# A change to a kernel

A Trainium2 kernel in raw Bass. Each change is traced through the code before it is run; then its result is given, and at the end why.

## The inputs

From the reference program:

~~~python
D_MODEL = 1024
BATCH = 1
SEQ = 1024
DEPTH = 1
DEC_BATCH = 1
DEC_SEQ = 32
PAST_LEN = 512
CHUNK = 64
HEAD_DIM = 64
FOX_HEADS = 8
SWA_HEADS = 8
SWA_KV_HEADS = 2
SWA_GROUP = SWA_HEADS // SWA_KV_HEADS
WINDOW = 128
WIN_CHUNKS = WINDOW // CHUNK
NUM_BUCKETS = 32
MAX_DISTANCE = 128
D_FF = 2816
CONV_W = 3
Q_BLOCK = 128
RMS_EPS = 1e-6
FORGET_BIAS_INIT = 3.0
FOX_W = FOX_HEADS * HEAD_DIM
SWA_W = SWA_HEADS * HEAD_DIM
SWA_KV_W = SWA_KV_HEADS * HEAD_DIM
IN_W = 3 * FOX_W + FOX_HEADS + SWA_W + 2 * SWA_KV_W + 2 * D_MODEL
SCALE = HEAD_DIM ** -0.5
kernel_name = 'hybrid_fox_swa_convffn_stream'
_drawn_inputs = setup_inputs
def setup_inputs(seed: int = 0) -> dict:
    key = jax.random.key(seed)
    ks = jax.random.split(key, 24)
    def nrm(k, shape, scale):
        return jax.random.normal(k, shape, jnp.float32) * scale
    return {
        'x_prompt': nrm(ks[0], (BATCH, SEQ, D_MODEL), 1.0),
        'x_sample': nrm(ks[1], (DEC_BATCH, DEC_SEQ, D_MODEL), 1.0),
        'cache_fox_k': nrm(ks[2], (DEPTH, DEC_BATCH, PAST_LEN, FOX_HEADS, HEAD_DIM), 1.0),
        'cache_fox_v': nrm(ks[3], (DEPTH, DEC_BATCH, PAST_LEN, FOX_HEADS, HEAD_DIM), 1.0),
        'cache_fox_logf': jax.nn.log_sigmoid(FORGET_BIAS_INIT + nrm(ks[4], (DEPTH, DEC_BATCH, PAST_LEN, FOX_HEADS), 1.0)),
        'cache_swa_k': nrm(ks[5], (DEPTH, DEC_BATCH, WINDOW, SWA_KV_HEADS, HEAD_DIM), 1.0),
        'cache_swa_v': nrm(ks[6], (DEPTH, DEC_BATCH, WINDOW, SWA_KV_HEADS, HEAD_DIM), 1.0),
        'state_ffn_conv': nrm(ks[7], (DEPTH, DEC_BATCH, CONV_W - 1, D_FF), 1.0),
        'rel_bias': nrm(ks[8], (NUM_BUCKETS, SWA_HEADS), 0.5),
        'norm_mix_pre': 1.0 + nrm(ks[9], (DEPTH, D_MODEL), 0.05),
        'norm_mix_post': 1.0 + nrm(ks[10], (DEPTH, D_MODEL), 0.05),
        'norm_ffn_pre': 1.0 + nrm(ks[11], (DEPTH, D_MODEL), 0.05),
        'norm_ffn_post': 1.0 + nrm(ks[12], (DEPTH, D_MODEL), 0.05),
        'w_in': nrm(ks[13], (DEPTH, D_MODEL, IN_W), D_MODEL ** -0.5),
        'fox_f_bias': FORGET_BIAS_INIT + nrm(ks[14], (DEPTH, FOX_HEADS), 0.5),
        'swa_sinks': nrm(ks[15], (DEPTH, SWA_HEADS), 0.5),
        'w_proj_fox': nrm(ks[16], (DEPTH, FOX_W, D_MODEL), FOX_W ** -0.5),
        'w_proj_swa': nrm(ks[17], (DEPTH, SWA_W, D_MODEL), SWA_W ** -0.5),
        'w_o': nrm(ks[18], (DEPTH, D_MODEL, D_MODEL), D_MODEL ** -0.5),
        'w_up': nrm(ks[19], (DEPTH, D_MODEL, 2 * D_FF), D_MODEL ** -0.5),
        'conv_w': nrm(ks[20], (DEPTH, CONV_W, D_FF), CONV_W ** -0.5),
        'conv_b': nrm(ks[21], (DEPTH, D_FF), 0.02),
        'w_down': nrm(ks[22], (DEPTH, D_FF, D_MODEL), D_FF ** -0.5),
    }
def setup_inputs(seed=0):
    import zlib
    import numpy as np
    out = dict(_drawn_inputs(seed))
    spreads = {}
    factors = {'swa_sinks': 8.0, 'conv_b': 4.812}
    for name, (base, spread) in spreads.items():
        noise = np.random.default_rng([zlib.crc32(name.encode()), seed]).standard_normal(out[name].shape)
        drawn = base * np.exp(spread * noise) if base else spread * noise
        out[name] = jnp.asarray(drawn.astype(out[name].dtype))
    for name, factor in factors.items():
        out[name] = (out[name] * factor).astype(out[name].dtype)
    return out
~~~

## The kernel

This version passes the check below. Parts that the changes do not touch are left out, as marked.

~~~python
import numpy as np
import concourse.bass as bass
from concourse import mybir
F32 = mybir.dt.float32
F32R = mybir.dt.float32r
ALU = mybir.AluOpType
ACT = mybir.ActivationFunctionType
AX = mybir.AxisListType
P = 128
D = 1024
KT = D // P
SEQ, DEC, PAST, WIN = 1024, 32, 512, 128
TOK = SEQ + DEC
NT = SEQ // P
HD = 64
HEADS = 8
PAIRS = HEADS // 2
# ... lines 18 to 21 left out
SCALE = HD ** -0.5
CH = TOK // 3
# ... lines 24 to 33 left out
SLABS = [("f", 0)]
for pair in range(PAIRS):
    if pair == 0:
        SLABS += [("fk", 0), ("fv", 0), ("fq", 0)]
    gate = 2 * pair + (pair > 0)
# ... lines 39 to 49 left out
SLAB = {name: n for n, name in enumerate(SLABS)}
# ... lines 51 to 56 left out
NRAW, NSPL = 2, 3
HB = TOK // 2
CB = HB // 2
# ... lines 60 to 62 left out
GAP = 2
# ... lines 64 to 66 left out
NOP, NRA, NRB, NIN = 4, 5, 6, 10
# ... lines 68 to 99 left out
def program(nc, x_prompt, x_sample, cache_fox_k, cache_fox_v, cache_fox_logf, cache_swa_k, cache_swa_v,
# ... lines 101 to 110 left out
    at = [(nc.sbuf_base + 63) // 64 * 64]
# ... lines 112 to 123 left out
    qs, _ = place("qs", [P, 2 * PAIRS, DEC])
# ... lines 125 to 127 left out
    raw, _ = place("raw", [P, NRAW, KT, P])
    ring_h, _ = place("ring_h", [P, NSPL, KT, P], F32R)
    ring_l, _ = place("ring_l", [P, NSPL, KT, P], F32R)
# ... lines 131 to 138 left out
    ktn, o2 = place("ktn", [P, TOK], offset=o_oth)
    vqn, o2 = place("vqn", [P, TOK], offset=o2 + 4 * TOK)
# ... lines 141 to 146 left out
    qsw, o_qf = place("qsw", [P, 4, SEQ], F32R)
# ... lines 148 to 202 left out
    wo = [place(f"wo{k}", [P, 2, D], F32R, offset=R1 + 8 * D * k)[0] for k in range(KT - 1)]
# ... lines 204 to 288 left out
    assert o2 + 4 * BLOCK <= o_t1f
# ... lines 290 to 298 left out
    bank = [nc.alloc_psum_tensor(f"bank{i}", [P, 512], F32) for i in range(8)]
    ident = cst[:, 0:P]
    sem = nc.alloc_semaphore
# ... lines 302 to 304 left out
    raw_in = [sem(f"raw_in{i}") for i in range(NRAW)]
    slab_split = sem("slab_split")
    x_in = [sem(f"x_in{i}") for i in range(NT + 1)]
    chunk_full = sem("chunk_full")
    freed_dve = sem("freed_dve")
# ... lines 310 to 326 left out
    hi_done = sem("hi_done")
    q_ready = sem("q_ready")
# ... lines 329 to 348 left out
    smp_cum = sem("smp_cum")
    gm_in = [sem("gm_in0"), sem("gm_in1")]
    gm2_in = [sem(f"gm2_in{i}") for i in range(4)]
    sig_done = sem("sig_done")
    m_ready = sem("m_ready")
    mf_out = [sem("mf_out0"), sem("mf_out1")]
# ... lines 355 to 360 stand in the diff
    mix_sq = sem("mix_sq")
    mix_free = sem("mix_free")
    x1_ready = sem("x1_ready")
    x1_out = [sem("x1_out0"), sem("x1_out1")]
    xt_in = [sem("xt_in0"), sem("xt_in1")]
    g_in = [sem("g_in0"), sem("g_in1")]
# ... lines 367 to 412 left out
    class Order:
        def __init__(self, eng, s):
            self.eng, self.s, self.v = eng, s, 0
        def link(self, ins):
            ins.then_inc(self.s, 1)
            self.v = self.v + 1
            self.eng.wait_ge(self.s, self.v)
        def mark(self, ins):
            ins.then_inc(self.s, 1)
# ... lines 422 to 428 left out
    def product_done(f, name, c):
        return len(PLAIN_ORDER) * PLAIN + 14 * (f - PLAIN) + 2 * PRODUCTS.index(name) + c + 1
# ... lines 431 to 488 left out
    def slab_chunks(n):
        return {"wf": 6, "ws": 6, "wo": 0}.get(SLABS[n][0], 3)
    first_chunk = [0]
    for n in range(S_FFN):
        first_chunk.append(first_chunk[-1] + slab_chunks(n))
    early = [(0, 0), (1, 0), (2, 0), (0, 1), (0, 2), (1, 1), (1, 2), (2, 1), (2, 2)]
    def position(n, c):
        return early.index((n, c)) if n < 3 else first_chunk[n] + c
    def slab_end(n):
        return max(position(n, c) for c in range(3)) + 1 if n < 3 else first_chunk[n + 1]
    owner = []
    for n in range(S_FFN):
        owner += ["act" if SLABS[n][0] == "gate" else "dve"] * slab_chunks(n)
    CHUNKS = len(owner)
    reads = {w: [sum(o == w for o in owner[:i]) for i in range(CHUNKS + 1)] for w in ("act", "dve")}
    freed = {"act": freed_act, "dve": freed_dve}
# ... lines 505 to 511 left out
    def fillers(p, s):
        if p == 0:
            i = s + 1
        elif p == 1:
            i = s - 1
        elif s in (-1, 3) or s > NU + 2:
# ... lines 518 to 523 left out
    SW_STEPS = 2 * NT + 4
    SW_CHUNKS = [(n, c) for n in range(SLAB["sq", 2], SLAB["gate", 15] + 1) for c in range(3)]
    SW_COUNT = [2 if s == NT else 1 for s in range(SW_STEPS)]
    assert sum(SW_COUNT) == len(SW_CHUNKS)
    def sw_fillers(s):
        i = sum(SW_COUNT[:s])
        return SW_CHUNKS[i:i + SW_COUNT[s]] if s >= 0 else []
# ... lines 531 to 546 left out
                at_unit.append(ti0)
                ti0 += len(halves(*UNITS[(s - 1) % NU][1:]))
    T_SMP = ti0
    row_turns = {i + k for pair_rows in at_row.values() for i in pair_rows for k in range(3)}
    T_SWA = T_SMP + 8 + 4
    SW_T = [(0 if qb else 1) for qb in range(NT)]
# ... lines 553 to 559 stand in the diff
    T_KW = SW_TI[KW_STEP - 1] - 1
    T_MIX = SW_TI[-1]
    S_FOX = PAIRS * PIECES
    S_SMP = S_FOX
    S_SW = S_SMP + 4
    U_SMP = PAIRS * NU
# ... lines 566 to 579 left out
    def cols(w, c, width=P):
        return w[:, :, c:c + width]
    def slab_source(n):
        name, i = SLABS[n]
        if name in ("wf", "ws"):
            w = w_proj_fox if name == "wf" else w_proj_swa
            return w[0].rearrange("(k p) c -> p k c", p=P)[:, :, 2 * P * i:2 * P * i + 2 * P]
        if name == "wo":
            return w_o[0][P * i:P * i + P, :]
        starts = dict(f=C_FF, fq=C_FQ, fk=C_FK, fv=C_FV, sq=C_SQ, sk=C_SK, sv=C_SV, gate=C_GA)
        if name == "gate" and i >= KT:
            return cols(win, C_GB + P * (i - KT))
        return cols(win, starts[name] + P * i)
    def raw_slot(n, like):
        r = raw[:, n % NRAW]
# ... lines 595 to 598 left out
    def kind(n):
        return "proj" if slab_chunks(n) == 6 else ("row" if SLABS[n][0] == "wo" else "col")
# ... lines 601 to 610 left out
    FW, FLOW = 64, 32
# ... lines 612 to 618 left out
    with nc.Block() as block:
        def flat(slot):
            return slot.rearrange("p k c -> p (k c)")
        @block.sync
        def _(sp):
            def load(n, count_expr, dst, src):
                sp.wait_ge(slab_split, count_expr)
                sp.dma_start(dst, src).then_inc(raw_in[n % NRAW], 16)
            def slab_load(n):
                wait(sp, slab_split, n - NRAW + 1)
                dst, src = raw_slot(n, kind(n)), slab_source(n)
                if n == S_F:
                    dst, src = dst[:, :, 0:FW], src[:, :, 0:FW]
                sp.dma_start(dst, src).then_inc(raw_in[n % NRAW], 16)
# ... lines 633 to 650 left out
            with nc.allow_non_contiguous_dma(reason="a few numbers"):
                for dst, src in loads:
                    sp.dma_start(dst, src).then_inc(setup_in, 16)
# ... lines 654 to 656 left out
            def up_load(f, j):
                n = S_FFN + 2 * f + j
                if f == 0:
                    sp.wait_ge(slab_split, n - NRAW + 1)
                elif f - 1 < PLAIN:
                    sp.wait_ge(slab_split, n - NRAW + 1)
                else:
                    sp.wait_ge(w_ready, blocks_made(f - 1, ("P2", "P4")[j]))
                sp.dma_start(raw[:, n % NRAW], cols(wup, j * FF + f * P)).then_inc(raw_in[n % NRAW], 16)
# ... lines 666 to 668 left out
            def down_load(name, x, k):
# ... lines 670 to 684 left out
                if name == "P1":
                    wait_room(sp, "raw_u" if k == 0 else "raw_v" if k == 1 else "P1" if k < 6 else "P6" if k < 10 else "P2")
                    dst = (a11 if x == "A" else w1)[k]
                elif x == "A21":
                    wait_room(sp, "P5" if k < 8 else "P3")
                    dst = a21[k]
                elif x == "A22":
                    wait_room(sp, "P4" if k < 8 else "P3")
                    dst = a22[k]
                elif x == "A":
                    j = HK * RING_A.index(name) + k
                    dst = ra[j % NRA]
# ... lines 697 to 701 left out
                else:
                    j = HK * RING_B.index(name) + k
                    dst = rb[j % NRB]
# ... lines 705 to 712 left out
                sp.dma_start(dst[:, :], src).then_inc(k_in[i % NIN], 16)
# ... lines 714 to 765 left out
        def weight_block(f, name):
            n = S_FFN + 2 * f
            ru, rv = flat(raw[:, n % NRAW]), flat(raw[:, (n + 1) % NRAW])
# ... lines 769 to 771 left out
        def slot(name):
# ... lines 773 to 775 left out
            return tuple(w[:, i // 2, 4 * (i % 2):4 * (i % 2) + 4, :] for w in (ring_h, ring_l))
        @block.gpsimd
        def _(pool):
            order = Order(pool, pool_seq)
            order.link(nc.gpsimd.memset(zero, 0.0))
            order.link(nc.gpsimd.memset(power, -0.5))
            def split(src, high, low):
                order.link(nc.gpsimd.tensor_tensor(high, src, zero.to_broadcast(list(src.shape)), ALU.add))
# ... lines 784 to 789 stand in the diff
                nc.gpsimd.tensor_tensor(stat[0:r, inv:inv + 1], stat[0:r, inv:inv + 1], power[0:r, :], ALU.pow
                                        ).then_inc(scale_ready, 1)
            def mix_scales(t):
                pool.wait_ge(mix_mean, t + 1)
                row_scale(rows(t), 5, 2)
                pool.wait_ge(mix_sq, 3 * t + 3)
                row_scale(rows(t), 12, 8)
            def pre_scales(tiles):
                for t in tiles:
                    pool.wait_ge(pre_sq, t + 1)
# ... lines 800 to 808 stand in the diff
                        high, src = ring_h[:, n, :, 0:FLOW], raw[:, n, :, 0:FLOW]
                        order.link(nc.gpsimd.tensor_tensor(high, src, zero.rearrange("p (k c) -> p k c", c=1)
                                                           .to_broadcast([P, KT, FLOW]), ALU.add))
                        nc.gpsimd.tensor_tensor(ring_h[:, n, :, FLOW:FLOW + HEADS], src[:, :, 0:HEADS],
                                                high[:, :, 0:HEADS].bitcast(F32), ALU.subtract).then_inc(slab_split, 1)
                    else:
# ... lines 815 to 817 left out
                else:
                    pool.wait_ge(wo_high, k + 1)
                    if k == KT - 1:
                        for e in range(2):
                            pool.wait_ge(m_sum, 3 * KT - 3 + e)
                            cols_e = slice(512 * e, 512 * e + 512)
                            nc.gpsimd.tensor_tensor(wo_last_l[e][:, :], flat(raw[:, n % NRAW])[:, cols_e],
                                                    wo_last_h[:, cols_e].bitcast(F32), ALU.subtract
                                                    ).then_inc(slab_split if e else wo_half, 1)
                        continue
                    nc.gpsimd.tensor_tensor(wo[k][:, 1, :], flat(raw[:, n % NRAW]), wo[k][:, 0, :].bitcast(F32),
                                            ALU.subtract).then_inc(slab_split, 1)
            for t in range(NT + 1):
                mix_scales(t)
                if t % 2 and t // 2 < 2:
                    n = S_FFN + t // 2
                    pool.wait_ge(raw_in[n % NRAW], 16 * (n // NRAW + 1))
                    pool.wait_ge(chunk_full, CHUNKS)
                    ring_split(n)
            def plain_slabs(f):
                for j in range(2):
                    n = S_FFN + 2 * f + j
                    pool.wait_ge(raw_in[n % NRAW], 16 * (n // NRAW + 1))
                    if n - NSPL >= S_FFN:
                        g, i = divmod(n - NSPL - S_FFN, 2)
                        pool.wait_ge(up_full, plain_done(g, (6, 7)[i]))
                    else:
                        pool.wait_ge(chunk_full, CHUNKS)
                    ring_split(n)
            def weight_sums(f):
                n = S_FFN + 2 * f
                for i in range(2):
                    pool.wait_ge(raw_in[(n + i) % NRAW], 16 * ((n + i) // NRAW + 1))
                ru, rv = flat(raw[:, n % NRAW]), flat(raw[:, (n + 1) % NRAW])
                order.link(nc.gpsimd.tensor_tensor(sw4[:, 0, :], rv[:, 0:512], rv[:, 512:1024], ALU.add))
                order.link(nc.gpsimd.tensor_tensor(sw4[:, 1, :], sw4[:, 0, :], ru[:, 0:512], ALU.subtract))
# ... lines 854 to 903 left out
        def _(pe):
# ... lines 905 to 912 left out
            def dense_chunk(n, c, k_tiles=KT, xh=ht_h, xl=ht_l, col=0, q=None):
                q = position(n, c) if q is None else q
                pe.wait_ge(slab_split, n + 1)
# ... lines 916 to 923 left out
                mm.then_inc(chunk_full, 1)
# ... lines 925 to 933 left out
            def dense_half(n, c, i):
                q = position(n, c)
                if i == 0:
                    pe.wait_ge(slab_split, n + 1)
# ... lines 938 to 942 left out
                if i:
                    mm.then_inc(chunk_full, 1)
            def forget_dense(c):
                q = position(S_F, c)
                pe.wait_ge(slab_split, S_F + 1)
# ... lines 948 to 954 left out
                mm.then_inc(chunk_full, 1)
# ... lines 956 to 1031 left out
            pe.wait_ge(freed_dve, reads["dve"][slab_end(SLAB["fk", 0])])
# ... lines 1033 to 1035 left out
            for p in range(PAIRS):
                for s in range(NU + 4 if p == LAST else NU):
# ... lines 1038 to 1046 left out
                    if p == 0 and s == 0:
                        pe.wait_ge(freed_dve, reads["dve"][slab_end(SLAB["fv", 0])])
                        row_tiles(vqn)
                    if s == K_ROWS[p]:
                        pe.wait_ge(freed_dve, reads["dve"][first_chunk[VALUES[p + 1]]])
                        row_tiles(ktn)
                    if s == V_ROWS[p]:
                        pe.wait_ge(freed_dve, reads["dve"][first_chunk[QUERIES[p + 1]]])
# ... lines 1055 to 1148 left out
            for s in range(SW_STEPS):
                if s == SMP_J:
                    sample_scores()
                elif s < len(SWU):
                    if s in Q_FIRST:
                        pe.wait_ge(q_ready, Q_FIRST[s])
# ... lines 1155 to 1169 left out
            for i in range(3 * KT):
# ... lines 1171 to 1174 left out
                pe.wait_ge(slab_split, n + 1)
                if i == 1:
                    pe.wait_ge(freed_act, reads["act"][first_chunk[S_WS]])
                    pe.wait_ge(freed_dve, reads["dve"][first_chunk[S_WS]])
# ... lines 1179 to 1183 left out
                mm.then_inc(chunk_full, 1)
# ... lines 1185 to 1190 left out
            for t in range(NT + 1):
                r = rows(t)
                pe.wait_ge(m_ready, M_FOX + 3 * (KT - 1) + min(2, (P * t + r - 1) // CH) + 1)
                if t == 1:
                    pe.wait_ge(m_ready, M_FOX + 3 * KT)
                for e in range(2):
                    wait(pe, mix_free, 2 * t + e - 5)
                    cols_e = slice(512 * e, 512 * e + 512)
                    for k in range(KT):
# ... lines 1200 to 1202 left out
                        elif t == 0 and (e == 0 or last):
                            pe.wait_ge(slab_split, SLAB["wo", k] + 1)
# ... lines 1205 to 1211 left out
            def plain_products(f):
                for i, (kind_, t, c) in enumerate(PLAIN_ORDER):
# ... lines 1214 to 1227 left out
                    pe.wait_ge(slab_split, n + 1)
# ... lines 1229 to 1358 left out
        def _(act):
            order = Order(act, act_seq)
            cp = ACT.Copy
            def copy(out, in_, scale=1.0):
                return nc.scalar.activation(out, in_, cp, scale=scale)
            act.dma_start(gbc[:, :], norm_mix_pre.to_broadcast([P, D])).then_inc(gbc_in, 16)
            act.dma_start(cst[:, :], consts).then_inc(ident_in, 16)
            def highs(i, outs):
                act.wait_ge(t_full, i + 1)
                for k, (o, b) in enumerate(outs(tbank(i))):
                    ins = copy(o, b)
                    if k == len(outs(tbank(i))) - 1:
                        ins.then_inc(t_high, 1)
# ... lines 1372 to 1376 left out
            def forget_lows(c):
                q = position(S_F, c)
                act.wait_ge(chunk_full, q + 1)
                copy(ls1[:, CH * c:CH * c + CH], bank[q % 3][FLOW:FLOW + HEADS, 0:CH]).then_inc(forget_low, 1)
# ... lines 1381 to 1399 left out
            def fold_low(v, w):
                act.wait_ge(pv_full, v + 1)
                wait(act, pv_free, v)
                copy(otmp[0:HD, 0:w], bank[7][HD:P, 0:w]).then_inc(pv_low, 1)
            def gate_store(i, c):
                j = 3 * i + c
                q = first_chunk[SLAB["gate", i]] + c
                act.wait_ge(chunk_full, q + 1)
                wait(act, gate_out[j % 2], 16 * (j // 2))
                copy(gst[:, j % 2, :], bank[q % 3][:, 0:CH]).then_inc(freed_act, 1)
                act.wait_ge(freed_act, reads["act"][q + 1])
                act.dma_start(d_gate[i][:, CH * c:CH * c + CH], gst[:, j % 2, :]).then_inc(gate_out[j % 2], 16)
            def query_highs(n, c, q_out, h0, sample):
                t0, w, d = split_tokens(c)
                q = first_chunk[n] + c
                act.wait_ge(chunk_full, q + 1)
# ... lines 1416 to 1419 left out
                copy(q_out[HD:P, h0 + 1, t0:t0 + w], b[HD:P, 0:w], SCALE).then_inc(hi_done, 1)
# ... lines 1421 to 1441 left out
            def head_keys(p, h, half):
                act.wait_ge(freed_dve, reads["dve"][slab_end(KEYS[p])])
                wait(act, s_full, (p - 1) * PIECES + BEFORE[HEAD_U * (h + 1)])
                ins = copy(kh[HD * half:HD * half + HD, h, :], ktn[HD * h:HD * h + HD, 0:SEQ])
                if half:
                    ins.then_inc(khi, 1)
            def head_queries(p, h):
                act.wait_ge(freed_dve, reads["dve"][first_chunk[QUERIES[p]] + 3])
# ... lines 1450 to 1453 left out
                copy(qf[HD * h:HD * h + HD, h, :], q[HD * h:HD * h + HD, 0:SEQ], SCALE).then_inc(qhi, 1)
            def head_values(p, h):
                act.wait_ge(kv_rows, 2 * p + 2)
                wait(act, pv_full, (p - 1) * V_PAIR + V_PAIR // 2 * (h + 1))
                copy(vhl[:, :, h, 0:HD], rowsn[:, 0:NT, HD * h:HD * h + HD]).then_inc(vhi, 1)
            def out_high(i):
                act.wait_ge(pv_free, V_PAIR * (i + 1))
                copy(ot_h[:, i, 0:SEQ], ot32[:, i, 0:SEQ]).then_inc(ot_high, 1)
            def sw_out_high(i):
                act.wait_ge(pv_free, V_SW + (NT if i < 2 else len(SWU)))
                copy(ot_h[:, i, 0:SEQ], ot32[:, i, 0:SEQ]).then_inc(ot_high, 1)
# ... lines 1465 to 1569 left out
            for c in range(3):
                query_highs(SLAB["sq", 1], c, qsw, 2, qs[:, PAIRS + 1, :])
# ... lines 1572 to 1582 left out
            for s in range(2):
                act.wait_ge(mf_out[s], 64)
            for dst, cache, new in ((kwn, cache_swa_k, sk_s), (vwn, cache_swa_v, sv_s)):
                act.dma_start(dst[:, 0, :], cache[0, 0].rearrange("t h d -> t (h d)")).then_inc(smp_in, 16)
                act.dma_start(dst[0:DEC, 1, :], new[0, 0, WIN - DEC:].rearrange("t h d -> t (h d)")).then_inc(smp_in, 16)
            for h in range(4):
# ... lines 1589 to 1605 stand in the diff
                    for k in range(sw_turns(j)):
                        highs(SW_TI[j] + k, lambda b: [(ptw_h[:, k, :], b[:, :])])
                if s >= 3 and SWU[s - 3]:
                    fold_low(V_SW + s - 3, 512)
                if s == SMP_J:
                    act.wait_ge(mx_ready, U_SW + SMP_J + 1)
# ... lines 1612 to 1615 left out
                elif s < len(SWU):
# ... lines 1617 to 1621 left out
                        x = p4[:, qb % 2, h, 0:w]
                        nc.scalar.activation(x, x, ACT.Exp, bias=att[:, 8 + a + h:9 + a + h],
                                             accum_out=att[:, 24 + a + h:25 + a + h])
                    nc.scalar.activation(att[:, 32 + a:36 + a], att[:, 16 + a:20 + a], ACT.Exp).then_inc(exp_done, 1)
                if s in SW_QUERIES:
                    sw_query_highs(*SW_QUERIES[s])
# ... lines 1628 to 1633 stand in the diff
                if s == NT + 5:
                    sw_out_high(1)
            for i in (2, 3):
                sw_out_high(i)
            for n, c in sw_fillers(SW_STEPS - 1):
                gate_store(SLABS[n][1], c)
            def gate_load2(i):
                j, c = divmod(i, 3)
                sl = slice(CH * c, CH * c + CH)
# ... lines 1643 to 1645 left out
            def merge_high(i):
                j, c = divmod(i, 3)
                act.wait_ge(m_sum, i + 1)
                copy(m_h[:, j, CH * c:CH * c + CH], merge_bank(i)[:, 0:CH]).then_inc(mh_done, 1)
            W_HIGHS = [1, 3, 5, 9, 12, 15, 18, 21]
            def out_weight_high(k):
                n = SLAB["wo", k]
                act.wait_ge(raw_in[n % NRAW], 16 * (n // NRAW + 1))
                high = wo_last_h[:, :] if k == KT - 1 else wo[k][:, 0, :]
                copy(high, flat(raw[:, n % NRAW])).then_inc(wo_high, 1)
            for s in range(2):
                act.wait_ge(gate_out[s], 16 * (23 - s))
            act.wait_ge(chunk_full, first_chunk[S_WS])
# ... lines 1659 to 1661 left out
            for i in range(3 * KT):
# ... lines 1663 to 1671 left out
                if i in W_HIGHS:
                    out_weight_high(W_HIGHS.index(i))
            merge_high(3 * KT - 1)
            act.wait_ge(chunk_full, CHUNKS)
# ... lines 1676 to 1705 left out
            def plain_evict(f, i):
# ... lines 1707 to 1715 left out
                for o, x, w in pieces(t, c):
                    dst = uext[:, f % 2, GAP + o:GAP + o + w] if kind_ == "u" else uv[f % 2][:, o:o + w]
                    ins = copy(dst, bank[b][:, x:x + w])
                ins.then_inc(up_act, 1)
            def weight_high(f, name):
                if name == "P1":
                    n = S_FFN + 2 * f
                    act.wait_ge(raw_in[n % NRAW], 16 * (n // NRAW + 1))
                if name == "P6":
                    act.wait_ge(sums_made, f - PLAIN + 1)
                if name == "P4":
                    n = S_FFN + 2 * f + 1
                    act.wait_ge(raw_in[n % NRAW], 16 * (n // NRAW + 1))
# ... lines 1729 to 1736 left out
                copy(h, x).then_inc(w_high, 1)
            def token_high(i):
                act.wait_ge(t_sum[i], 1)
                if i == 1:
                    act.wait_ge(up_full, plain_done(PLAIN - 1, 7))
                    copy(m_h[:, 0:4, HB:TOK], t1f[:, :, :]).then_inc(t_hi[i], 1)
                else:
                    g = {2: 0, 3: 1, 0: 2}[i]
                    copy(tb[g][0][:, :, :], tb[g][2][:, :, :]).then_inc(t_hi[i], 1)
            def p1_out(f, c):
# ... lines 1747 to 1749 left out
                copy(p1s[:, CB * c:CB * c + CB], bank[c][:, 0:CB]).then_inc(up_act, 1)
            def c11_out(f, c):
# ... lines 1752 to 1754 left out
                copy(uext[:, f % 2, GAP + CB * c:GAP + CB * c + CB], bank[c][:, 0:CB]).then_inc(up_act, 1)
            def operand_highs(s):
# ... lines 1757 to 1768 left out
                copy(o[0][:, :], raw_a(name, k)[:, :]).then_inc(a_high, 1)
# ... lines 1770 to 1773 left out
                copy(o[2][:, :], raw_b(name, k)[:, :]).then_inc(b_high, 1)
            def sample_high(i):
                act.wait_ge(ysr_in, 16 * (i + 1))
                act.wait_ge(up_full, product_done(FT - 1, "P7", 1))
                copy(ysm[:, HK * i:HK * i + HK, 0:DEC], ysr[i][:, :, :]).then_inc(ysm_high, 1)
            def move_out(name, dst):
                for t in range(4):
                    wait_tile(act, name, t)
                    copy(dst[t][:, :], bank[PRODUCT_BANKS[name][t]][:, :]).then_inc(act_moved, 1)
            def move_sample(name, dst):
                wait_tile(act, name, 3)
                copy(dst[0:2 * DEC, :], bank[SAMPLE[name][0]][0:2 * DEC, :]).then_inc(act_moved, 1)
# ... lines 1786 to 1846 left out
            for s in range(4, N_STEPS):
# ... lines 1848 to 1860 left out
                if name == "P4" and k == 3:
                    act.wait_ge(sum_a, sum_a_made("P7", HK - 1))
                    copy(jks[0][0:DEC, :], h0[DEC:2 * DEC, :]).then_inc(fin_fold, 1)
# ... lines 1864 to 1875 left out
            copy(jks[1][0:DEC, :], z1[DEC:2 * DEC, :]).then_inc(fin_fold, 1)
# ... lines 1877 to 1882 left out
        def _(dve):
            order = Order(dve, dve_seq)
# ... lines 1885 to 1899 left out
            def copy_chunk(dst, q, c):
                dve.wait_ge(chunk_full, q + 1)
                V.tensor_copy(dst[:, CH * c:CH * c + CH], bank[q % 3][:, 0:CH]).then_inc(freed_dve, 1)
            def forget_chunk(c):
# ... lines 1904 to 1906 left out
                V.scalar_tensor_tensor(ls0[:, CH * c:CH * c + CH], bank[q % 3][0:HEADS, 0:CH], smallf[0:HEADS, 0:1],
                                       ls1[:, CH * c:CH * c + CH], ALU.add, ALU.add).then_inc(freed_dve, 1)
            def early_chunk(dst, n, c):
                copy_chunk(dst, position(n, c), c)
            for t in range(NT + 1):
# ... lines 1912 to 1916 left out
                V.scalar_tensor_tensor(hn[0:r, t % 2, :], xin[0:r, t, :], stat[0:r, 27 + t:28 + t], gbc[0:r, :],
                                       ALU.mult, ALU.mult).then_inc(h_rows, 1)
# ... lines 1919 to 1929 left out
            dve.wait_ge(freed_dve, position(S_F, 2) + 1)
            V.scalar_tensor_tensor(lsr[:, 0, :], ls0[:, :], -1.0, ls0[:, :], ALU.mult, ALU.max).then_inc(misc_dve, 1)
# ... lines 1932 to 1956 left out
            V.tensor_tensor_scan(cum[:, SEQ + PAST:], ones[:, 0:DEC], lsr[:, 0, SEQ:TOK],
                                 cum[:, SEQ + PAST - 1:SEQ + PAST], ALU.mult, ALU.subtract).then_inc(misc_dve, 1)
            hi = [0]
            def query_lows(n, c, q_out, h0):
                t0, w, _ = split_tokens(c)
                hi[0] += 1
                dve.wait_ge(hi_done, hi[0])
# ... lines 1964 to 1966 left out
                V.scalar_tensor_tensor(q_out[0:HD, h0 + 1, t0:t0 + w], b[HD:P, 0:w], SCALE,
                                       q_out[HD:P, h0 + 1, t0:t0 + w].bitcast(F32), ALU.mult, ALU.subtract
                                       ).then_inc(freed_dve, 1)
# ... lines 1970 to 1989 left out
            def head_query_lows(p, h):
                f = 2 * p + h
                dve.wait_ge(qhi, f + 1)
                hi_rows, lo_rows = slice(HD * h, HD * h + HD), slice(HD * (1 - h), HD * (1 - h) + HD)
                q = vqn if p else qn0
                V.scalar_tensor_tensor(qf[lo_rows, h, :], q[hi_rows, 0:SEQ], SCALE, qf[hi_rows, h, :].bitcast(F32),
                                       ALU.mult, ALU.subtract).then_inc(kq_ready, 1)
# ... lines 1997 to 2106 left out
            for g in range(2):
# ... lines 2108 to 2116 left out
                V.tensor_scalar(att[:, 2 + g:3 + g], att[:, 0:1], -1.0, None, ALU.mult).then_inc(mx_ready, 1)
            for i in range(PAIRS):
                out_low(i)
            for g in range(2):
# ... lines 2121 to 2123 left out
                V.tensor_scalar(pss[:, g, :], pss[:, g, :], att[:, 6:7], None, ALU.mult).then_inc(p_ready, 1)
# ... lines 2125 to 2132 left out
                for h in range(2):
                    for e in range(2):
                        c = 2 * DEC * e + DEC * h
                        ins = V.tensor_copy(o3[HD * h:HD * h + HD, 2 * g + e, :], pv[HD * h:HD * h + HD, e, c:c + DEC])
                ins.then_inc(pv_free, 1)
# ... lines 2138 to 2141 left out
            for c in range(3):
                query_lows(SLAB["sq", 1], c, qsw, 2)
            dve.wait_ge(freed_dve, reads["dve"][slab_end(SLAB["sq", 1])])
            V.tensor_copy(att[0:1, 60:61], att_one).then_inc(q_ready, 1)
            for j in range(KT):
# ... lines 2147 to 2149 left out
                for c in range(3):
                    q = first_chunk[S_WF] + 3 * j + c
                    dve.wait_ge(chunk_full, q + 1)
                    V.tensor_tensor(mst[:, j % 2, CH * c:CH * c + CH], bank[q % 3][:, 0:CH],
                                    gm[:, j % 2, CH * c:CH * c + CH], ALU.mult).then_inc(freed_dve, 1)
                dve.wait_ge(freed_dve, reads["dve"][first_chunk[S_WF] + 3 * j + 3])
# ... lines 2156 to 2158 left out
            def sw_maxima(j):
# ... lines 2160 to 2164 left out
                for h in range(4):
# ... lines 2166 to 2168 left out
                    ins = V.tensor_tensor_reduce(
# ... lines 2170 to 2172 left out
                    if h % 2 == 1:
                        ins.then_inc(s_free, 1)
                dve.wait_ge(s_free, S_SW + 2 * j + 2)
                link(V.tensor_tensor(att[:, 44:48], att[:, 44:48], smallf[:, 8 + 4 * g:12 + 4 * g], ALU.max))
                link(V.tensor_scalar(att[:, 8 + a:12 + a], att[:, 44:48], -1.0, None, ALU.mult))
                V.tensor_tensor(att[:, 16 + a:20 + a], smallf[:, 8 + 4 * g:12 + 4 * g], att[:, 44:48],
                                ALU.subtract).then_inc(mx_ready, 1)
            def sw_normalise(j):
# ... lines 2181 to 2187 left out
                for h in range(4):
                    ins = V.tensor_scalar(p4[:, qb % 2, h, 0:w], p4[:, qb % 2, h, 0:w], att[:, 40 + h:41 + h],
                                          None, ALU.mult)
                ins.then_inc(p_ready, 1)
            def sw_sums(j):
                g, qb = SWU[j]
                v = V_SW + j
                dve.wait_ge(pv_low, v_low(v))
                pv = bank[7][0:HD, :].rearrange("p (i e c) -> p i e c", i=2, e=2)
                ot = otmp[0:HD, :].rearrange("p (i e c) -> p i e c", i=2, e=2)
                dst = slice(P * qb, P * qb + P)
# ... lines 2199 to 2214 stand in the diff
                dve.wait_ge(hi_done, hi[0])
                for g in range(2):
                    for h in range(4):
                        a = HD * (h % 2)
                        ins = V.tensor_copy(qg[HD * g:HD * g + HD, DEC * h:DEC * h + DEC],
                                            qs[a:a + HD, PAIRS + 2 * g + h // 2, :])
                ins.then_inc(misc_dve, 1)
            def sample_maxima():
# ... lines 2223 to 2232 left out
                link(V.tensor_scalar(att[:, 2:4], att[:, 0:2], -1.0, None, ALU.mult))
                V.tensor_tensor(att[:, 6:8], smallf[:, 16:18], att[:, 0:2], ALU.subtract).then_inc(mx_ready, 1)
            def sample_normalise():
# ... lines 2236 to 2239 left out
                for g in range(2):
                    ins = V.tensor_scalar(psw[:, g, :], psw[:, g, :], att[:, 50 + g:51 + g], None, ALU.mult)
                ins.then_inc(p_ready, 1)
# ... lines 2243 to 2248 left out
            def sample_outputs():
                dve.wait_ge(pv_full, V_SW + SMP_J + 1)
                o3 = o32[:, 0:PAIRS * DEC].rearrange("p (i c) -> p i c", i=PAIRS)
                for g in range(2):
                    for h in range(4):
                        a = HD * (h % 2)
                        ins = V.tensor_copy(o3[a:a + HD, 2 * g + h // 2, :],
                                            bank[7][HD * g:HD * g + HD, P * g + DEC * h:P * g + DEC * h + DEC])
                ins.then_inc(pv_free, 1)
# ... lines 2258 to 2263 left out
            for s in range(SW_STEPS):
# ... lines 2265 to 2268 left out
                elif s < len(SWU):
# ... lines 2270 to 2272 left out
                elif 2 <= s < len(SWU) + 2:
                    for k in range(sw_turns(s - 2)):
                        lows(SW_TI[s - 2] + k, lambda b: (ptw_l[:, k, :], b[:, :], ptw_h[:, k, :]))
                if s - 1 == SMP_J:
                    sample_normalise()
                elif 1 <= s <= len(SWU):
                    sw_normalise(s - 1)
                if s - 3 == SMP_J:
# ... lines 2281 to 2291 stand in the diff
                    out_low(PAIRS + 1)
            for i in (2, 3):
                out_low(PAIRS + i)
            V.tensor_copy(att[0:1, 60:61], att_one).then_inc(ot_done, 1)
            def merge_low(i):
                j, c = divmod(i, 3)
                sl = slice(CH * c, CH * c + CH)
                dve.wait_ge(mh_done, i + 1)
                V.tensor_tensor(m_l[:, j, sl], merge_bank(i)[:, 0:CH], m_h[:, j, sl].bitcast(F32), ALU.subtract
                                ).then_inc(m_ready, 1)
            for i in range(3 * KT):
                j, c = divmod(i, 3)
                q = first_chunk[S_WS] + i
                sl = slice(CH * c, CH * c + CH)
                dve.wait_ge(sig_done, KT + i + 1)
                dve.wait_ge(chunk_full, q + 1)
                b = merge_bank(i)[:, 0:CH]
                V.tensor_tensor(b, b, gate2[i % 4][:, :], ALU.mult).then_inc(freed_dve, 1)
                if i >= 1:
                    merge_low(i - 1)
                dve.wait_ge(freed_dve, reads["dve"][q + 1])
                V.tensor_tensor(b, b, fox2[i % 4][:, :], ALU.add).then_inc(m_sum, 1)
            merge_low(3 * KT - 1)
            def mix_low(t):
                r = rows(t)
                for e in range(2):
                    k, c = slice(4 * e, 4 * e + 4), slice(P * t, P * t + r)
# ... lines 2319 to 2322 left out
            for t in range(NT + 1):
# ... lines 2324 to 2328 left out
                for e in range(2):
                    V.scalar_tensor_tensor(x1[0:r, t % 2, 512 * e:512 * e + 512], mix_bank(t, e)[0:r, :],
                                           stat[0:r, 5:6], g_post[0:r, 512 * e:512 * e + 512], ALU.mult, ALU.mult
# ... lines 2332 to 2340 left out
                V.scalar_tensor_tensor(h2n[0:r, :], x1[0:r, t % 2, :], stat[0:r, 12:13], g_ffn[0:r, :],
                                       ALU.mult, ALU.mult).then_inc(h_rows, 1)
# ... lines 2343 to 2351 left out
            def conv_taps(f, taps):
                x, o = uext[:, f % 2], conv[f % 2]
                W2 = TOK + GAP
                if 0 in taps:
# ... lines 2356 to 2360 left out
                    link(V.tensor_scalar(o[:, :], x[:, 0:W2], cwt[:, 0, f:f + 1], cwt[:, 3, f:f + 1], ALU.mult, ALU.add))
# ... lines 2362 to 2368 left out
            def gated(f):
# ... lines 2370 to 2372 left out
                V.tensor_tensor(conv[f % 2][:, :], conv[f % 2][:, :], uv[f % 2][:, :], ALU.mult).then_inc(y_done, 1)
# ... lines 2374 to 2410 left out
            def out_sum(f, what, c):
# ... lines 2412 to 2416 left out
                for o, i, w in pieces(t, c):
                    dst = uext[:, f % 2, GAP + o:GAP + o + w] if what == "c12" else uv[f % 2][:, o:o + w]
                    ins = V.tensor_tensor(dst, bank[b + c][:, i:i + w], x[:, CB * c + i:CB * c + i + w], ALU.add)
                ins.then_inc(up_dve, 1)
            def operand_sums(s):
# ... lines 2422 to 2437 left out
                if name == "P7":
# ... lines 2439 to 2442 left out
                    V.tensor_tensor(raw_b("P7", k)[:, :], raw_b("P7", k)[:, :],
                                    ra[(HK * RING_A.index("P7") + k) % NRA][:, :], ALU.subtract).then_inc(sum_b, 1)
# ... lines 2445 to 2567 left out
            for t in (2, 3):
                dve.wait_ge(scale_ready, 3 * (NT + 1) + FINAL.index(t) + 1)
# ... lines 2570 to 2573 left out
def constants():
# ... lines 2575 to 2580 left out
    half, exact = 16, 8
# ... lines 2582 to 2610 left out
~~~

## The check

Each version is built for the chip and then run in the instruction-level simulator with its race detector on. The run must end, and the outputs must be finite and agree with the reference within bounds. A version can fail by a data race, a semaphore race, a deadlock, NaN or inf, wrong values, a read of memory that it has not written, or a refusal by the build. The simulator fills memory that was never written with NaN and refuses most reads of bytes that still belong to an earlier tile. The race detector takes semaphore waits and drains, with what follows from them, as order. Queue order serves between TensorE's matmuls and transposes, except in the row-tile case below; on another engine it does not order a compute instruction's write after an earlier compute instruction's read, whatever the distance. It also counts as data races, when nothing orders them, two engines on one PSUM bank and 32-partition quadrant, reads included; two matmuls from different row tiles of one tiling mode into one bank and quadrant; and two Pool instructions in which different Q7 cores both read or both write the same 16 partitions, the cores being counted from each operand's start partition. A wait on an engine's compute instruction covers its earlier compute instructions. Most reads of SBUF or PSUM bytes last written under another tensor's name are refused, padding included.

## Change 1, to the kernel above

~~~diff
--- before.py
+++ after.py
@@ -355,6 +355,7 @@
     m_sum = sem("m_sum")
     mh_done = sem("mh_done")
     wo_high = sem("wo_high")
+    sw_slab_high = sem("sw_slab_high")
     wo_half = sem("wo_half")
     bias_in = sem("bias_in")
     mixed = sem("mixed")
@@ -553,7 +554,13 @@
     SWU = [(0, qb) for qb in range(NT)] + [None] + [(1, qb) for qb in range(NT)]
     SMP_J, KW_STEP = NT, NT - 2
     SW_QUERIES = {NT - 1: (0, 0), NT: (0, 1), NT + 1: (1, 0), NT + 2: (1, 1)}
+    SW_SLABS = [SLAB["gate", 12], SLAB["gate", 13], SLAB["gate", 14], SLAB["gate", 15], SLAB["ws", 0], SLAB["ws", 1]]
+    SW_QUERY_LOWS = {SLAB["gate", 14]: ((0, 0), (0, 1)), SLAB["gate", 15]: ((1, 0), (1, 1))}
+    HI_SAMPLE = 4
     Q_FIRST = {0: 1, SMP_J + 1: 3, SMP_J + 1 + NT // 2: 5}
+    def sw_high_step(n):
+        return next(s + 1 for s in range(SW_STEPS) if sw_fillers(s)
+                    and max(first_chunk[m] + c + 1 for m, c in sw_fillers(s)) >= slab_end(n - NSPL))
     def sw_turns(j):
         return 2 - SW_T[SWU[j][1]] if SWU[j] else 2
     SW_TI = [T_SWA + sum(sw_turns(i) for i in range(j)) + (j >= KW_STEP - 1) for j in range(len(SWU) + 1)]
@@ -784,6 +791,17 @@
                 nc.gpsimd.tensor_tensor(low, src, high.bitcast(F32), ALU.subtract).then_inc(slab_split, 1)
             def ring_split(n):
                 split(flat(raw[:, n % NRAW]), flat(ring_h[:, n % NSPL]), flat(ring_l[:, n % NSPL]))
+            def sw_query_lows(half, i):
+                cols = slice(SEQ // 2 * half, SEQ // 2 * half + SEQ // 2)
+                for h in range(2):
+                    pool.wait_ge(hi_done, HI_SAMPLE + 4 * half + 2 * i + h + 1)
+                    hi_rows, lo_rows = slice(HD * h, HD * h + HD), slice(HD * (1 - h), HD * (1 - h) + HD)
+                    low = nc.gpsimd.tensor_tensor(qsw[lo_rows, 2 * i + h, cols], (ktn, vqn)[i][hi_rows, cols],
+                                                  qsw[hi_rows, 2 * i + h, cols].bitcast(F32), ALU.subtract)
+                    if h == 0:
+                        order.link(low)
+                low.then_inc(q_ready, 1)
+                pool.wait_ge(q_ready, 2 * half + i + 2)
             def row_scale(r, inv, mean_square):
                 order.link(nc.gpsimd.tensor_scalar(stat[0:r, inv:inv + 1], stat[0:r, mean_square:mean_square + 1],
                                                    EPS, None, ALU.add))
@@ -800,9 +818,18 @@
                     row_scale(rows(t), 27 + t, t)
             pre_scales(range(0, 3))
             for n in range(S_FFN):
+                if n in SW_QUERY_LOWS:
+                    pool.wait_ge(slab_split, n)
+                    for half, i in SW_QUERY_LOWS[n]:
+                        sw_query_lows(half, i)
                 pool.wait_ge(raw_in[n % NRAW], 16 * (n // NRAW + 1))
                 name, k = SLABS[n]
-                if name != "wo":
+                if n in SW_SLABS:
+                    pool.wait_ge(chunk_full, slab_end(n - NSPL))
+                    pool.wait_ge(sw_slab_high, SW_SLABS.index(n) + 1)
+                    nc.gpsimd.tensor_tensor(flat(ring_l[:, n % NSPL]), flat(raw[:, n % NRAW]),
+                                            flat(ring_h[:, n % NSPL]).bitcast(F32), ALU.subtract).then_inc(slab_split, 1)
+                elif name != "wo":
                     if n >= NSPL:
                         pool.wait_ge(chunk_full, slab_end(S_WS if SLABS[n] == ("ws", 3) else n - NSPL))
                     if n == S_F:
@@ -1589,17 +1616,21 @@
                 act.dma_start(bsw[DEC * h:DEC * h + DEC, :, :],
                               bass.AP(tensor=d_rel.tensor, offset=h * P * RELS + P - 1,
                                       ap=[[RELS - 1, DEC], [4 * P * RELS, 2], [1, WKEYS]])).then_inc(smp_in, 16)
+            def sw_weight_high(n):
+                act.wait_ge(raw_in[n % NRAW], 16 * (n // NRAW + 1))
+                act.wait_ge(chunk_full, slab_end(n - NSPL))
+                copy(flat(ring_h[:, n % NSPL]), flat(raw[:, n % NRAW])).then_inc(sw_slab_high, 1)
             def sw_query_highs(half, i):
                 cols = slice(SEQ // 2 * half, SEQ // 2 * half + SEQ // 2)
                 act.wait_ge(s_full, S_SW + NT * (half + 1))
                 for h in range(2):
-                    copy(qsw[HD * h:HD * h + HD, 2 * i + h, cols], (ktn, vqn)[i][HD * h:HD * h + HD, cols], SCALE
+                    copy(qsw[HD * h:HD * h + HD, 2 * i + h, cols], (ktn, vqn)[i][HD * h:HD * h + HD, cols]
                          ).then_inc(hi_done, 1)
             for s in range(SW_STEPS):
                 if s == NT - 1:
                     act.wait_ge(freed_dve, reads["dve"][slab_end(SLAB["sq", 3])])
-                    copy(qs[:, PAIRS + 2, :], ktn[:, SEQ:TOK], SCALE)
-                    copy(qs[:, PAIRS + 3, :], vqn[:, SEQ:TOK], SCALE).then_inc(hi_done, 1)
+                    copy(qs[:, PAIRS + 2, :], ktn[:, SEQ:TOK])
+                    copy(qs[:, PAIRS + 3, :], vqn[:, SEQ:TOK]).then_inc(hi_done, 1)
                 if 2 <= s < len(SWU) + 2 and SWU[s - 2]:
                     j = s - 2
                     act.wait_ge(pv_full, V_SW + j)
@@ -1628,6 +1659,9 @@
                 for n, c in sw_fillers(s - 1):
                     if SLABS[n][0] == "gate":
                         gate_store(SLABS[n][1], c)
+                for n in SW_SLABS:
+                    if s == sw_high_step(n):
+                        sw_weight_high(n)
                 if s == NT + 4:
                     act.wait_ge(q_ready, 5)
                     sw_out_high(0)
@@ -2199,16 +2233,12 @@
                 V.tensor_tensor(ot32[0:HD, 2 * g:2 * g + 2, dst], pv[:, :, 0, :], ot[:, :, 0, :], ALU.add)
                 V.tensor_tensor(ot32[HD:P, 2 * g:2 * g + 2, dst], pv[:, :, 1, :], ot[:, :, 1, :], ALU.add
                                 ).then_inc(pv_free, 1)
-            def sw_query_lows(half, i):
-                cols = slice(SEQ // 2 * half, SEQ // 2 * half + SEQ // 2)
-                for h in range(2):
-                    hi[0] += 1
-                    dve.wait_ge(hi_done, hi[0])
-                    hi_rows, lo_rows = slice(HD * h, HD * h + HD), slice(HD * (1 - h), HD * (1 - h) + HD)
-                    ins = V.scalar_tensor_tensor(qsw[lo_rows, 2 * i + h, cols], (ktn, vqn)[i][hi_rows, cols], SCALE,
-                                                 qsw[hi_rows, 2 * i + h, cols].bitcast(F32), ALU.mult, ALU.subtract)
-                ins.then_inc(q_ready, 1)
+            def scaled_chunk(dst, q, c):
+                dve.wait_ge(chunk_full, q + 1)
+                V.tensor_scalar(dst[:, CH * c:CH * c + CH], bank[q % 3][:, 0:CH], SCALE, None, ALU.mult
+                                ).then_inc(freed_dve, 1)
             def sample_queries():
+                assert hi[0] == HI_SAMPLE - 1
                 dve.wait_ge(t_full, T_KW + 1)
                 V.tensor_copy(kwt[:, :], tbank(T_KW)[:, 0:WKEYS]).then_inc(t_free, 1)
                 hi[0] += 1
@@ -2281,11 +2311,9 @@
                     sample_outputs()
                 elif s >= 3:
                     sw_sums(s - 3)
-                if s in SW_QUERIES:
-                    sw_query_lows(*SW_QUERIES[s])
                 for n, c in sw_fillers(s - 1):
                     if SLABS[n][0] == "sq":
-                        copy_chunk(ktn if SLABS[n][1] == 2 else vqn, first_chunk[n] + c, c)
+                        scaled_chunk(ktn if SLABS[n][1] == 2 else vqn, first_chunk[n] + c, c)
                 if s == NT + 5:
                     out_low(PAIRS)
                 if s == NT + 6:
~~~

### Trace

1. Hunks in order.
- New semaphore `sw_slab_high`.
- New constants `SW_SLABS` (gate 12..15, ws 0, ws 1), `SW_QUERY_LOWS` (keys gate 14, gate 15), `HI_SAMPLE = 4`, function `sw_high_step`.
- Pool gains `sw_query_lows`: reads `ktn`/`vqn` and the high rows of `qsw`, writes the low rows, waits `hi_done`, increments and waits `q_ready`.
- Pool slab loop: calls it before gate 14 and gate 15; for `SW_SLABS` writes only `ring_l`, after `chunk_full` and `sw_slab_high`.
- ScalarE gains `sw_weight_high` (`raw` to `ring_h`); `SCALE` leaves the `qsw` and `qs` copies.
- ScalarE step loop calls `sw_weight_high(n)` at `sw_high_step(n)`.
- VectorE loses `sw_query_lows`, gains `scaled_chunk` and an assert on `hi[0]`.
- VectorE step loop uses `scaled_chunk` for sq 2 and sq 3.

2. Filler schedule. `SW_STEPS` = 20 and `SW_COUNT` sums to 21, so `SW_CHUNKS` holds 7 slabs from sq 2 to gate 15. Lines 39 to 49 are left out; the names used give sq 2, sq 3, one slab X, gate 12, 13, 14, 15. Chunk indices: sq2 0-2, sq3 3-5, X 6-8, g12 9-11, g13 12-14, g14 15-17, g15 18-20. Step s carries chunk s for s < 8, step 8 carries 8 and 9, step s > 8 carries s+1.

3. `sw_high_step(n)`, with `NSPL` = 3. g12 reuses the ring slot of sq3 (ends at chunk 5, step 5): 6. g13 needs X (chunk 8, step 8): 9. g14 needs g12 (chunk 11, step 10): 11. g15 needs g13 (14, step 13): 14. ws0, if it follows g15, needs g14 (17, step 16): 17. ws1 needs g15 (20, step 19): 20. Is 20 outside `range(SW_STEPS)`, leaving Pool on `sw_slab_high >= 6` for ever? `slab_chunks` gives "wo" 0 and "ws" 6, and step 2 rests on a guess at the list; the count is tested next.

4. Test of step 2 against the printed lines. `act.wait_ge(gate_out[s], 16 * (23 - s))` before the merge gives 23 + 22 = 45 stores, 15 gates of 3 chunks, or a deliberately partial wait; with 16 gates slot 0 would reach 24. So the last stores may be excluded, and this does not fix the list. `gate = 2 * pair + (pair > 0)` gives 0, 3, 5, 7 for the pairs, so gates up to about 8 are used in the pair phase; 9 to 15 are seven gates, and only five slabs besides sq 2 and sq 3 fit in the 21 chunks. These five are gates 11 to 15 if numbering is in order, so X is gate 11. Its position is open. The VectorE wait at step `NT - 1` on `slab_end(SLAB["sq", 3])` needs sq 3 drained by step 7: a chunk issued at step s is copied at VectorE step s+1. With sq3 second, it drains at step 6. With sq3 third (chunks 6-8), chunk 8 is issued at TensorE step 8, after ScalarE's step 7 wait; TensorE step 8 `sample_scores` needs the sample queries from that ScalarE step, so sq3 is second. Gate 15 closes the range by construction, ending at chunk 20, step 19.

5. What follows gate 15. `act.wait_ge(chunk_full, first_chunk[S_WS])` after the loop, and the Pool case `slab_end(S_WS if SLABS[n] == ("ws", 3) ...)`, show ws slabs come after all gates. The merge loop runs `3 * KT` = 24 chunks from `first_chunk[S_WS]`, four ws slabs of 6. "wo" slabs with 0 chunks are interleaved: `W_HIGHS = [1, 3, 5, 9, ...]` has ScalarE copy wo 0 at merge step 1, wo 1 at 3, wo 2 at 5. Only `NRAW` = 2 raw slots exist, so the loading order follows use. Is a wo slab placed between gate 15 and ws 1? If it stood before ws 0 or ws 1, Pool would need `wo_high` from merge step 1 before splitting that ws slab. For ws 0 this is a cycle in the passing code: merge step 0 needs ws 0 split. For ws 1 it is possible (ws0, wo0, ws1): then ws1 − 3 is g15 minus zero offset: g15, ws0, wo0, ws1 gives n − 3 = g15 again, step 20. With g15, ws0, ws1 directly, n − 3 is g14: the list g14, g15, ws0, ws1 has ws1 − 3 = g14. This corrects step 3.

6. Step 3 redone with indices sq2=0, sq3=1, X=2, g12=3, g13=4, g14=5, g15=6, ws0=7, ws1=8. g12 − 3 = sq2 (chunk 2): step 3. g13: sq3 (5): 6. g14: X (8): 9. g15: g12 (11, step 10): 11. ws0: g13 (14, step 13): 14. ws1: g14 (17, step 16): 17. All six lie below 20 and rise, so `sw_slab_high` counts 1..6 in list order. The ws 3 special case fits ws0, ws1 adjacent with wo slabs behind.

7. Cycles. ScalarE step 9: `sw_query_highs` comes before `sw_weight_high(g14)`, which needs `raw_in` of g14; that load waits `slab_split >= n - 1`, g12 split, long done. Pool before g14 waits `hi_done` 5..8 (ScalarE steps 7, 8), then `sw_slab_high >= 3` (step 9). Before g15 it waits `hi_done` 9..12 (steps 9, 10), then step 11. ScalarE step 11 needs `raw_in` of g15, after g13 split; step 14 needs ws0, after g14 split; step 17 needs ws1, after g15 split. TensorE waits `q_ready` 3 at step 9 and 5 at step 13; neither depends on later TensorE work: highs at step 10 wait `s_full >= S_SW + 16`, reached at step 7. g14 is first used at step 14, g15 at 17. No loop closes.

8. Counts. `hi[0]`: `query_lows` for sq 1 adds 3; whether sq 0 also adds 3 is in left-out lines, and the assert demands 3 at `sample_queries`. `query_highs` takes `h0` = 2 for sq 1, which points to an sq 0 call with `h0` = 0; if that call goes through `query_lows`, `hi[0]` is 6 and the build stops. The printed lines show one call only. `q_ready`: 1 from VectorE, Pool adds 2..5, each followed by its own wait `2*half+i+2`; `hi_done >= 5` follows ScalarE step 7, which follows TensorE step 0 and its `q_ready >= 1`.

9. Pool operands. `low` reads partitions 0-63 and writes 64-127 for h=0, the reverse for h=1. The check counts as a race two Pool instructions where different cores both read or both write the same 16 partitions, when nothing orders them. h=0 to h=1: `order.link(low)`. h=1 to the next: `pool.wait_ge(q_ready, ...)`. Previous split to the first low: `pool.wait_ge(slab_split, n)`. Both inputs start at the same partition; all operands are SBUF. The Trainium skill, GPSIMD Engine Reference, has core k own partitions 16k..16k+15 for ordinary compute; whether the build refuses an output shifted by 64 partitions, the Trainium skill does not say. The check's counting from each operand's start partition allows for such shifts.

10. Data order. Low rows overwrite group-0 queries in `qsw`; ScalarE's `s_full` wait precedes `hi_done`, which orders them. `ktn`/`vqn` writes reach Pool through `freed_dve` then `hi_done`. `ring_h` rewrite waits `chunk_full`; `raw` reload waits Pool's `slab_split`, which follows `sw_slab_high`. `SCALE` = 0.125 is applied once, over all 3×352 columns, sample columns included. Later writers over columns 0:SEQ of `ktn`, `vqn` follow `q_ready >= 5` at ScalarE step 12 and TensorE step 13.

11. Weighing. No certain fault shows. Possible ones: a build refusal (assert, shifted Pool output), then a Pool race. The riskiest access is the shifted `qsw` write, closed by `order.link(low)` and the `q_ready` wait. A pass is the likely outcome.

Verdict before the run: it passes the check (chance of passing: 66 in 100).

### Result

The version passed the check. It also gave the right result on a Trainium2 chip.

## Why change 1 passed

A near version failed with a data race:

~~~text
RaceCondition: Serialization hazard (Pool instruction with Q7 core 4 writing SBUF partitions 64-79 then Pool instruction with Q7 core 0 writing SBUF partitions 64-79): the earlier instruction is Pool instruction #97 and engine Pool is only synchronized with Pool instructions through #95 when the current instruction issues; two Q7 cores both reading, or both writing, the same 16 SBUF partitions at the same time can corrupt data and hang the Pool engine (seen on trn2 hardware). Make the Pool engine wait for the earlier instruction's completion before it issues the current one.
Earlier instruction:
[cut]
~~~

From that version to this one:

~~~diff
--- before.py
+++ after.py
@@ -797,7 +797,10 @@
                     pool.wait_ge(hi_done, HI_SAMPLE + 4 * half + 2 * i + h + 1)
                     hi_rows, lo_rows = slice(HD * h, HD * h + HD), slice(HD * (1 - h), HD * (1 - h) + HD)
-                    ins = nc.gpsimd.tensor_tensor(qsw[lo_rows, 2 * i + h, cols], (ktn, vqn)[i][hi_rows, cols],
+                    low = nc.gpsimd.tensor_tensor(qsw[lo_rows, 2 * i + h, cols], (ktn, vqn)[i][hi_rows, cols],
                                                   qsw[hi_rows, 2 * i + h, cols].bitcast(F32), ALU.subtract)
-                ins.then_inc(q_ready, 1)
+                    if h == 0:
+                        order.link(low)
+                low.then_inc(q_ready, 1)
+                pool.wait_ge(q_ready, 2 * half + i + 2)
             def row_scale(r, inv, mean_square):
                 order.link(nc.gpsimd.tensor_scalar(stat[0:r, inv:inv + 1], stat[0:r, mean_square:mean_square + 1],
@@ -816,6 +819,8 @@
             pre_scales(range(0, 3))
             for n in range(S_FFN):
-                for half, i in SW_QUERY_LOWS.get(n, ()):
-                    sw_query_lows(half, i)
+                if n in SW_QUERY_LOWS:
+                    pool.wait_ge(slab_split, n)
+                    for half, i in SW_QUERY_LOWS[n]:
+                        sw_query_lows(half, i)
                 pool.wait_ge(raw_in[n % NRAW], 16 * (n // NRAW + 1))
                 name, k = SLABS[n]
~~~

The weak point is the Pool `sw_query_lows`, whose output `qsw[lo_rows, 2 * i + h, cols]` starts 64 partitions away from its inputs. The rule comes from the check and the message: two Pool instructions in which different Q7 cores both read or both write the same 16 partitions need a wait, with cores counted from each operand's start partition. For h=0 the output starts at partition 64, so core 0 writes 64-79. A 128-partition Pool write gives 64-79 to core 4. That is the pair in the message; the earlier instruction is likely the `ring_l` subtract of the preceding slab, which the near version left unwaited. On trn2 this has been seen to corrupt data and hang the engine, as the message says; no chip run of the near version is shown.

`pool.wait_ge(slab_split, n)` closes it: slabs 0 to n-1 each add 1, so the value n means that subtract has completed. `order.link(low)` separates h=0 from h=1, and `pool.wait_ge(q_ready, 2 * half + i + 2)`, with values 2, 3, 4, 5, separates h=1 from the next Pool instruction; removing either alone is not run. In the kernel before the change these lows ran on VectorE, so no shifted write stood here on Pool. The Trainium skill, GPSIMD Engine Reference, states that consecutive Pool instructions are no barrier between cores.

The trace in hindsight. Step 9 decided it, naming all three Pool waits; step 11 omits the `slab_split` wait, likely the one the message concerns. Step 9's fixed map, core k on partitions 16k to 16k+15, is false for an operand that does not start at partition 0: core k handles start+16k to start+16k+15. Step 3, "g12 reuses the ring slot of sq3", is false under its own list (sq2, n − 3), and its other five entries are off by one slab in the same way; step 6 corrected them. Step 4 calls the `reads["dve"][slab_end(SLAB["sq", 3])]` wait a "VectorE wait": ScalarE issues it. Step 5, "g15, ws0, wo0, ws1 gives n − 3 = g15", stands: by that list ws1 − 3 is g15. Steps 2 to 7 rest on a guessed slab order, step 8 on left-out lines. The pass settles the assert, the range of `sw_high_step` and the shifted output.

To carry over. When an instruction moves to Pool with an output that starts at a different partition from its neighbours' operands, check for a completion wait on both sides: against the Pool instruction before it and the one after it.
